# Two transformer layers: two feed-forwards around a three-branch gated sequence mixer

A Trainium2 kernel in Tile, and a series of changes to it. Each change is traced through the code, then its result is given.

The kernel streams all weights from HBM in units of up to four 128-row blocks, splits each unit into a high and a low part (`wh`, `wl`), and forms every weight product as three accumulating matmuls into the `acc` PSUM tiles. Each chunk covers both token or channel halves, and a `done_` method evacuates its PSUM tile when the last unit has been added. The attention and retention work of the mixer is written as generators that `tick` advances one segment at a time between the weight matmuls, so that their small steps fill in among the large ones. Scores are written to PSUM tiles of tag `S`, probabilities to SBUF tiles of tags `an` (two slots) and `af` (one slot), and value products to PSUM tag `U`. Tile derives the semaphores and slot releases from the tile accesses, while the tick order decides which generator is issued first.

## The inputs

The reference program's inputs, by name, type and shape:

~~~text
x: float32 [1, 256, 1024]
positions: int32 [1, 256]
w_in: float32 [2, 1024, 14336]
gate_bias: float32 [2, 3072]
attn_sinks: float32 [2, 16]
w_proj_a: float32 [2, 768, 1024]
w_proj_b: float32 [2, 1024, 1024]
w_proj_c: float32 [2, 1024, 1024]
w_out: float32 [2, 1024, 1024]
ffn1_up: float32 [2, 1024, 5632]
ffn1_down: float32 [2, 2816, 1024]
ffn2_up: float32 [2, 1024, 5632]
ffn2_down: float32 [2, 2816, 1024]
ln1_g: float32 [2, 1024]
ln1_b: float32 [2, 1024]
ln2_g: float32 [2, 1024]
ln2_b: float32 [2, 1024]
ln3_g: float32 [2, 1024]
ln3_b: float32 [2, 1024]
~~~

## The kernel

This version passes the check below.

~~~python
import math
from collections import deque
from contextlib import ExitStack
import numpy as np
import concourse.bass as bass
import concourse.tile as tile
from concourse import mybir
F32 = mybir.dt.float32
F32R = mybir.dt.float32r
BF16 = mybir.dt.bfloat16
I32 = mybir.dt.int32
AF = mybir.ActivationFunctionType
OP = mybir.AluOpType
PS = bass.MemoryType.PSUM
S, D, DEPTH, DFF = 256, 1024, 2, 2816
NA, HB, HC = 12, 16, 8
ALPHA = float(np.float32((2.0 * DEPTH) ** 0.25))
EPS = float(np.float32(1e-5))
NEG = -1e30
AW = 768
OFF_QB = 9 * AW
OFF_KB = OFF_QB + 1024
OFF_CQ = OFF_KB + 256
OFF_CK = OFF_CQ + 512
OFF_CV = OFF_CK + 512
OFF_CG = OFF_CV + 1024
OFF_G = OFF_CG + 1024
NEAR_ORDER = np.concatenate([np.arange(r, 128, 4) for r in range(4)])
HEAD_ORDER = np.array([16 * (n // 32) + n % 16 + 32 * (n % 32 // 16) for n in range(64)])
SWAP = [i ^ 16 for i in range(32)]
def up_cols(j):
    return np.concatenate([np.arange(256 * j, 256 * j + 256), DFF + np.arange(256 * j, 256 * j + 256)])
def a_cols(part, s):
    return part * AW + 256 * s + np.arange(256)
def roped(cols):
    return cols.reshape(-1, 64)[:, HEAD_ORDER].reshape(-1)
def mixer_chunks():
    out = []
    for n in range(2):
        out.append(("cv", n, OFF_CV + 512 * n + np.arange(512)))
    out.append(("cq", 0, roped(OFF_CQ + np.arange(512))))
    out.append(("ck", 0, roped(OFF_CK + np.arange(512))))
    for n in range(2):
        out.append(("bq", n, roped(OFF_QB + 512 * n + np.arange(512))))
    aqk = lambda s, g: out.append(("aqk", (s, g), np.concatenate([roped(a_cols(3 * g, s)), roped(a_cols(3 * g + 1, s))])))
    out.append(("bkv", 0, np.concatenate([roped(OFF_KB + np.arange(128)), OFF_KB + 128 + np.arange(128), a_cols(2, 0)])))
    for n in range(2):
        out.append(("cg", n, OFF_CG + 512 * n + np.arange(512)))
    for s in range(3):
        for g in range(3):
            aqk(s, g)
        if s == 1:
            out.append(("av0", 0, np.concatenate([a_cols(2, 1), a_cols(2, 2)])))
        out.append(("avf", s, np.concatenate([a_cols(5, s), a_cols(8, s)])))
    return out
def k_groups(kt):
    r = kt % 4
    return ([(0, r)] if r else []) + [(k, 4) for k in range(r, kt, 4)]
def plan():
    out = []
    std = lambda n: 512 * n + np.arange(512)
    def ffn(w):
        for j in range(11):
            out.append((w + "_up", "up", j, up_cols(j), 8))
        for n in range(2):
            out.append((w + "_down", "down", n, std(n), 22))
    ffn("ffn1")
    for kind, arg, cols in mixer_chunks():
        out.append(("w_in", kind, arg, cols, 8))
    gate = lambda b, n: out.append(("w_in", "gate", (b, n), OFF_G + 1024 * b + std(n), 8))
    proj = lambda b, n, w, kt: out.append((w, "proj", (b, n), std(n), kt))
    for n in range(2):
        proj(1, n, "w_proj_b", 8)
    for n in range(2):
        gate(1, n)
    for b, w, kt in ((2, "w_proj_c", 8), (0, "w_proj_a", 6)):
        for n in range(2):
            gate(b, n)
            proj(b, n, w, kt)
    for n in range(2):
        out.append(("w_out", "out", n, std(n), 8))
    ffn("ffn2")
    return out
def unit_order():
    p = plan()
    units = [(c, k, n) for c, (_, _, _, _, kt) in enumerate(p) for k, n in k_groups(kt)]
    return p, units
def masks():
    i = np.arange(256)
    near = 128 + NEAR_ORDER[:, None] - i
    far = np.arange(128)[:, None] % 64 - i[:64]
    d = i[128:, None] - i
    ok = [(near >= 0) & (near <= 128), far >= 0, (far >= 0) & (far % 4 == 0), (d >= 0) & (d <= 127)]
    return np.ascontiguousarray(np.where(np.concatenate(ok, axis=1), 0.0, NEG).astype(np.float32))
def decay():
    f = np.float32
    h = np.arange(HC, dtype=f)
    lg = np.log1p(-np.exp2(f(-5.0) - h))
    i = np.arange(256, dtype=f)
    rel = i[None, :] - np.arange(128, dtype=f)[:, None]
    t = np.exp(lg[:, None, None] * np.maximum(rel, f(0.0)))
    t = np.where(rel >= 0, t, f(0.0)) * f(0.125)
    return np.ascontiguousarray(t.transpose(1, 0, 2)).astype(f)
class Kernel:
    PREP = 3
    STAGE = 3
    SLABS = 8
    def __init__(self, ctx, tc, a):
        self.tc, self.nc, self.a = tc, tc.nc, a
        self.ctx = ctx
        pool = lambda n, **k: ctx.enter_context(tc.tile_pool(name=n, **k))
        self.per = pool("per", bufs=1)
        self.wst = pool("wst", bufs=self.STAGE)
        self.whl = pool("whl", bufs=4)
        self.sml = pool("sml", bufs=4)
        self.acc = pool("acc", bufs=4, space=PS)
        self.pt = pool("pt", bufs=1, space=PS)
        self.p1 = pool("p1", bufs=1, space=PS)
        self.tasks, self.fresh = [[], []], []
        self.pairs = []
        self.last = -3
        self.waiting = deque()
        self.now = 0
    def start(self, gen):
        self.fresh.append(gen)
    def queue(self, gen, kind):
        self.waiting.append((self.now + 2, gen, kind))
    def step(self, gens):
        alive = []
        for g in gens:
            try:
                next(g)
                alive.append(g)
            except StopIteration:
                pass
        return alive
    def tick(self, half):
        self.pairs = self.step(self.pairs)
        alive = self.step(self.tasks[half])
        kind = self.waiting and self.waiting[0][0] <= self.now and self.waiting[0][2]
        if kind and {"two": half == 1, "pair": self.now >= self.last + 4, "quad": not self.pairs}[kind]:
            g = self.waiting.popleft()[1]
            next(g)
            (alive if kind == "two" else self.pairs).append(g)
            self.last = self.now
        self.tasks[half] = alive + self.fresh
        self.fresh = []
        self.now += 1
    def busy(self):
        return self.waiting or self.fresh or self.pairs or self.tasks[0] or self.tasks[1]
    def drain(self):
        while self.busy():
            self.tick(0)
            self.tick(1)
    def build_units(self):
        self.chunks, self.units = [], []
        off = 0
        for l in range(DEPTH):
            p, us = unit_order()
            base = len(self.chunks)
            for c, (w, kind, arg, cols, kt) in enumerate(p):
                self.chunks.append(dict(layer=l, gemm=w, kind=kind, arg=arg, kt=kt, left=[0, 0], ps=[None, None],
                                        idx=c))
            for c, k, n in us:
                self.units.append((base + c, k, n, off))
                off += 128 * n * 512
        for c, k, n, _ in self.units:
            self.chunks[c]["left"][0] += 1
            self.chunks[c]["left"][1] += 1
        self.dma_next = 0
        self.hi_next = self.lo_next = 0
        self.staged, self.ready = {}, {}
    def dma_until(self, u):
        while self.dma_next <= min(u, len(self.units) - 1):
            _, _, n, off = self.units[self.dma_next]
            t = self.wst.tile([128, 4, 512], F32, name="ws")
            w = self.a["w"]
            src = bass.AP(tensor=w.tensor, offset=w.offset + off, ap=[[n * 512, 128], [1, n * 512]])
            self.nc.sync.dma_start(t[:, :n].rearrange("p k n -> p (k n)"), src)
            self.staged[self.dma_next] = t
            self.dma_next += 1
    def dma_early(self, v, k):
        _, _, n, off = self.units[v]
        if k == 0:
            self.staged[v] = self.wst.tile([128, 4, 512], F32, name="ws")
            self.ready[v] = tuple(self.whl.tile([128, 4, 512], F32R, name=x) for x in ("wh", "wl"))
            self.dma_next = self.hi_next = self.lo_next = v + 1
        w = self.a["w"]
        self.nc.sync.dma_start(self.staged[v][:, k], bass.AP(tensor=w.tensor, offset=w.offset + off + 512 * k,
                                                             ap=[[n * 512, 128], [1, 512]]))
    def split_early(self, v, ks):
        for k in ks:
            self.split(*(x[:, k] for x in self.ready[v]), self.staged[v][:, k])
        if k == 3:
            self.dma_until(v + self.STAGE)
    def hi_until(self, u):
        while self.hi_next <= min(u, len(self.units) - 1):
            v = self.hi_next
            n = self.units[v][2]
            self.dma_until(v)
            wh = self.whl.tile([128, 4, 512], F32R, name="wh")
            wl = self.whl.tile([128, 4, 512], F32R, name="wl")
            self.ready[v] = (wh, wl)
            self.nc.scalar.activation(wh[:, :n], self.staged[v][:, :n], AF.Copy)
            self.hi_next += 1
    def lo_until(self, u):
        self.hi_until(u)
        while self.lo_next <= min(u, len(self.units) - 1):
            v = self.lo_next
            n = self.units[v][2]
            ws = self.staged.pop(v)
            wh, wl = self.ready[v]
            self.nc.vector.tensor_tensor(wl[:, :n], ws[:, :n], wh[:, :n].bitcast(F32), op=OP.subtract)
            self.lo_next += 1
            self.dma_until(v + self.STAGE)
    def mm_unit(self, u, t, mid=None, tick=False):
        nc = self.nc
        c, k0, n, _ = self.units[u]
        ch = self.chunks[c]
        if ch["ps"][t] is None:
            ch["ps"][t] = self.acc.tile([128, 512], F32, name="acc")
        ps = ch["ps"][t]
        wh, wl = self.ready[u]
        if k0 == 0 and t == 0:
            if ch["kind"] == "avf" and ch["arg"] == 2:
                assert self.b_done == 4
                self.queue_yT(1, 8)
            elif ch["kind"] == "gate" and ch["arg"] == (2, 0):
                self.queue_yT(2, 8)
            elif ch["kind"] == "gate" and ch["arg"] == (0, 0):
                self.drain()
                self.queue_yT(0, 6)
        ch["left"][t] -= 1
        parts = self.parts(ch, t)
        for i, (c0, c1, f) in enumerate(parts):
            for k in range(n):
                if mid and k == n // 2:
                    mid()
                pairs = f(k0 + k, wh[:, k], wl[:, k])
                for j, (a, b) in enumerate(pairs):
                    first = k0 + k == 0 and i == 0 and j == 0
                    last = ch["left"][t] == 0 and k == n - 1 and j == 2
                    nc.tensor.matmul(ps[:, c0:c1], a, b, start=first, stop=last, skip_group_check=len(parts) > 1)
        if tick:
            self.tick(t)
        if ch["left"][t] == 0:
            getattr(self, "done_" + ch["kind"])(ch, t, ps)
            ch["ps"][t] = None
    def parts(self, ch, t):
        kind = ch["kind"]
        def pairs(k):
            if kind == "down":
                return self.hT[0][:, k], self.hT[1][:, k]
            if kind in ("proj", "out"):
                hi, lo = (self.mT if kind == "out" else self.yT[ch["arg"][0]])[k // 4]
                return hi[:, k % 4], lo[:, k % 4]
            return self.xT[0][:, k], self.xT[1][:, k]
        def tokens(i, order, c0=0, c1=512):
            def f(k, wh, wl):
                h, l = (order(v, i) for v in pairs(k))
                return (l, wh[:, c0:c1]), (h, wl[:, c0:c1]), (h, wh[:, c0:c1])
            return f
        def channels(b):
            def f(k, wh, wl):
                h, l = pairs(k)
                c = slice(128 * b, 128 * b + 128)
                return (wl[:, c], h), (wh[:, c], l), (wh[:, c], h)
            return f
        nat = lambda v, i: v[:, 128 * i:128 * i + 128]
        if kind in ("cq", "ck", "bq", "aqk", "gate", "proj") or kind == "up" and ch["arg"] > 1 or kind == "bkv" and t == 0:
            return [(256 * b, 256 * b + 256, channels(2 * t + b)) for b in range(2)]
        if kind == "bkv":
            return [(256 * i, 256 * i + 256, tokens(i, nat, 256)) for i in range(2)]
        return [(0, 512, tokens(t, nat))]
    def setup(self):
        nc, a = self.nc, self.a
        self.x = [self.per.tile([128, 1024], F32, name=f"x{t}") for t in range(2)]
        self.ident = self.per.tile([128, 128], F32, name="ident")
        load = lambda t, n: nc.sync.dma_start(self.x[t][:, 512 * n:512 * n + 512],
                                              a["x"][128 * t:128 * t + 128, 512 * n:512 * n + 512])
        nc.scalar.dma_start(self.ident, a["ident"])
        load(0, 0)
        self.dma_early(0, 0)
        load(0, 1)
        for k in range(1, 4):
            self.dma_early(0, k)
        load(1, 0)
        load(1, 1)
        for v in (1, 2):
            for k in range(4):
                self.dma_early(v, k)
        self.dma_until(self.STAGE - 1)
        self.xT = [self.per.tile([128, 8, 256], F32R, name=f"xT{i}") for i in range(2)]
        self.mask = self.per.tile([128, 640], F32, name="mask")
        self.sink = self.per.tile([128, DEPTH, HB], F32, name="sink")
        self.nhalf = self.per.tile([128, 4], F32, name="nhalf")
        nc.vector.memset(self.nhalf, -0.5)
        self.cos = self.per.tile([128, 256], F32, name="cos")
        self.sin = self.per.tile([128, 256], F32, name="sin")
        self.gbias = self.per.tile([128, DEPTH, 3, 8], F32, name="gbias")
        self.st = [self.per.tile([128, 2, 6], F32, name=f"st{t}") for t in range(2)]
    def warm_up(self, n):
        if n == 6:
            self.zero = self.fp.tile([128, 512], BF16, name="zero")
            self.nc.vector.memset(self.zero, 0.0)
            self.warm = self.p1.tile([128, 512], F32, name="S", bufs=2)
        for _ in range(n):
            self.nc.tensor.matmul(self.warm, self.zero[:, :128], self.zero, start=True, stop=True)
    def late_setup(self):
        nc, a, p = self.nc, self.a, self.fp
        sk, ps = a["attn_sinks"], a["pos"]
        pos = p.tile([128, 256], I32, name="pos")
        freq = p.tile([128, 2], F32, name="freq")
        for _ in range(4):
            yield
        q = nc.sync
        q.dma_start(pos, bass.AP(tensor=ps.tensor, offset=ps.offset, ap=[[0, 128], [1, 256]]))
        q.dma_start(freq, a["freq"])
        q.dma_start(self.gbias.rearrange("p l b n -> p (l b n)"), a["gate_bias"])
        q.dma_start(self.sink, bass.AP(tensor=sk.tensor, offset=sk.offset, ap=[[0, 128], [HB, DEPTH], [1, HB]]))
        q.dma_start(self.mask, a["mask"])
        for _ in range(6):
            yield
        ang = p.tile([128, 256], F32, name="ang")
        n = p.tile([128, 256], F32, name="n")
        nc.vector.tensor_copy(n, pos)
        nc.vector.tensor_scalar(ang, n, freq[:, 0:1], None, op0=OP.mult)
        yield
        nc.vector.tensor_scalar(n, ang, float(1.0 / (2.0 * math.pi)), None, op0=OP.mult)
        nc.vector.tensor_scalar(n, n, 12582912.0, None, op0=OP.add)
        nc.vector.tensor_scalar(n, n, 12582912.0, None, op0=OP.subtract)
        yield
        rest = 2.0 * math.pi
        for bits in (7, 7, 7, 24):
            u = 2.0 ** (math.floor(math.log2(rest)) - bits + 1)
            part = round(rest / u) * u if bits == 24 else math.floor(rest / u) * u
            rest -= part
            nc.vector.scalar_tensor_tensor(ang, n, -float(part), ang, op0=OP.mult, op1=OP.add)
        yield
        lim = 3.1415925
        nc.vector.tensor_scalar(ang, ang, lim, -lim, op0=OP.min, op1=OP.max)
        nc.scalar.activation(self.sin, ang, AF.Sin, scale=freq[:, 1:2])
        nc.vector.tensor_scalar(n, ang, -1.0, None, op0=OP.mult)
        nc.vector.tensor_tensor(ang, ang, n, op=OP.max)
        yield
        nc.vector.tensor_scalar(ang, ang, -1.0, math.pi / 2.0, op0=OP.mult, op1=OP.add)
        nc.scalar.activation(self.cos, ang, AF.Sin)
        yield
    def load_gain(self, queue, which, l, tiles):
        self.g, self.b = tiles
        for t, n in ((self.g, "g"), (self.b, "b")):
            v = self.a[f"ln{which}_{n}"]
            queue.dma_start(t, bass.AP(tensor=v.tensor, offset=v.offset + l * D, ap=[[0, 128], [1, D]]))
    def split(self, hi, lo, ps):
        self.nc.scalar.activation(hi, ps, AF.Copy)
        self.nc.vector.tensor_tensor(lo, ps, hi.bitcast(F32), op=OP.subtract)
    def x_transposes(self, t, js=(0, 1)):
        nc = self.nc
        for j in js:
            pool, tag, n = ((self.pt, "T", 1), (self.p1, "S", 2))[j]
            ps = pool.tile([128, 4, 128], F32, name=tag, bufs=n)
            for k in range(4):
                c = 512 * j + 128 * k
                nc.tensor.transpose(ps[:, k], self.x[t][:, c:c + 128], self.ident)
            sl = lambda v: v[:, 4 * j:4 * j + 4, 128 * t:128 * t + 128]
            self.split(sl(self.xT[0]), sl(self.xT[1]), ps)
    def residual(self, t, n, ps, scale):
        nc = self.nc
        xs = self.x[t][:, 512 * n:512 * n + 512]
        nc.vector.scalar_tensor_tensor(xs, xs, scale, ps, op0=OP.mult, op1=OP.add)
        nc.vector.bn_stats(self.st[t][:, n], xs)
    def norm(self, t, eps):
        nc = self.nc
        mv = self.sml.tile([128, 2], F32, name="mv")
        nc.vector.bn_aggr(mv, self.st[t])
        rs = self.sml.tile([128, 1], F32, name="rs")
        nc.vector.tensor_scalar(rs, mv[:, 1:2], eps, None, op0=OP.add)
        nc.gpsimd.tensor_tensor(rs, rs, self.nhalf[:, 0:1], op=OP.pow)
        for n in range(2):
            sl = slice(512 * n, 512 * n + 512)
            xs = self.x[t][:, sl]
            nc.vector.scalar_tensor_tensor(xs, xs, mv[:, 0:1], self.g[:, sl], op0=OP.subtract, op1=OP.mult)
            nc.vector.scalar_tensor_tensor(xs, xs, rs, self.b[:, sl], op0=OP.mult, op1=OP.add)
    def done_up(self, ch, t, ps):
        nc, j = self.nc, ch["arg"]
        if j > 1:
            if t == 0:
                self.sa = self.fp.tile([128, 512], F32, name="sa", bufs=2)
                nc.scalar.activation(self.sa, ps, AF.Silu)
                return
            h = self.fp.tile([128, 2, 256], F32, name="h", bufs=2)
            nc.vector.tensor_tensor(h, self.sa, ps, op=OP.mult)
            self.split(self.hT[0][:, 2 * j:2 * j + 2], self.hT[1][:, 2 * j:2 * j + 2], h)
            return
        sa = self.fp.tile([128, 512], F32, name="sa", bufs=2)[:, :256]
        nc.scalar.activation(sa, ps[:, :256], AF.Silu)
        if t == 0:
            self.h = self.fp.tile([128, 2, 256], F32, name="h", bufs=2)
        nc.vector.tensor_tensor(self.h[:, t], sa, ps[:, 256:], op=OP.mult)
        if t == 1:
            self.start(self.h_transposes(j, self.h))
    def h_transposes(self, j, h):
        nc = self.nc
        ps = self.pt.tile([128, 2, 256], F32, name="T")
        for b in range(2):
            for t in range(2):
                nc.tensor.transpose(ps[:, b, 128 * t:128 * t + 128], h[:, t, 128 * b:128 * b + 128], self.ident)
        self.split(self.hT[0][:, 2 * j:2 * j + 2], self.hT[1][:, 2 * j:2 * j + 2], ps)
        yield
    def done_down(self, ch, t, ps):
        n = ch["arg"]
        self.residual(t, n, ps, 2.0 * ALPHA)
        if n == 1:
            self.norm(t, 4.0 * EPS)
    def rope(self, dst, ps):
        nc = self.nc
        n = ps.shape[1]
        t1, t2 = (self.mp.tile([128, 2, 256], F32, name="rt", bufs=3)[:, :n] for _ in range(2))
        trig = lambda v: v[:, None, :].to_broadcast([128, n, 256])
        nc.vector.stream_shuffle(t2, ps, SWAP)
        nc.vector.tensor_tensor(t1, ps, trig(self.cos), op=OP.mult)
        nc.vector.tensor_tensor(t2, t2, trig(self.sin), op=OP.mult)
        dst(t1, t2)
    def roped(self, half, ps, slab, order="nat"):
        dst = slab[:, 2 * half:2 * half + 2]
        ps = ps.rearrange("p (b t) -> p b t", b=2)
        def add(t1, t2):
            if order == "nat":
                self.nc.vector.tensor_tensor(dst, t1, t2, op=OP.add)
                return
            for b in range(2):
                if order == "quad":
                    v = lambda x: x[:, b].rearrange("p (a c) -> p c a", c=4)
                    d = dst[:, b].rearrange("p (c a) -> p c a", c=4)
                else:
                    v = lambda x: x[:, b].rearrange("p (t a c) -> p t c a", t=2, c=4)
                    d = dst[:, b].rearrange("p (t c a) -> p t c a", t=2, c=4)
                self.nc.vector.tensor_tensor(d, v(t1), v(t2), op=OP.add)
        self.rope(add, ps)
    def new_slab(self):
        return self.mp.tile([128, 4, 256], F32, name="slab", bufs=self.SLABS)
    def new_y(self, form="p (t c) -> p t c", n=2):
        d = dict(zip("bt" if n == 8 else "tc", (n, 2048 // n)))
        return self.mp.tile([128, 2048], F32, name="y", bufs=3).rearrange(form, **d)
    def done_aqk(self, ch, t, ps):
        s, g = ch["arg"]
        if t == 0:
            self.aqk[s, g] = self.new_slab()
        self.roped(t, ps, self.aqk[s, g], "quad" if g else "nat" if t else "near")
    def done_av0(self, ch, t, ps):
        if t == 0:
            self.vn = self.mp.tile([128, 2, 2, 256], F32, name="vn")
        self.nc.scalar.activation(self.vn[:, :, t], ps.rearrange("p (s c) -> p s c", s=2), AF.Copy)
    def done_avf(self, ch, t, ps):
        nc, s = self.nc, ch["arg"]
        if t == 0:
            self.vf[s] = self.mp.tile([128, 4, 256], F32, name="va", bufs=2)
            self.stage = self.new_slab().rearrange("p (t g) c -> p t g c", t=2)
        nc.scalar.activation(self.stage[:, t], ps.rearrange("p (g c) -> p g c", g=2), AF.Copy)
        for r in range(4):
            for g in range(2):
                p0 = 64 * g + 32 * t
                nc.gpsimd.dma_start(self.vf[s][p0:p0 + 32, r], self.stage[r::4, t, g])
        if t == 1:
            self.queue(self.a_quad(s), "quad")
    def done_bkv(self, ch, t, ps):
        nc = self.nc
        if t == 1:
            self.y[0] = self.new_y("p (b t) -> p b t", 8)
            nc.scalar.activation(self.y[0][:, 6:8], ps.rearrange("p (t c) -> p t c", t=2), AF.Copy)
            for n in range(2):
                for b in range(4):
                    self.queue(self.b_pair(n, b), "pair")
            return
        self.kb = self.mp.tile([128, 2, 256], F32, name="kb")
        self.vb = self.mp.tile([128, 2, 128], F32, name="vb")
        def add(t1, t2):
            for n in range(2):
                r = slice(64 * n, 64 * n + 64)
                for e in range(2):
                    nc.vector.tensor_tensor(self.kb[64 * e:64 * e + 64, n], t1[r, 0], t2[r, 0], op=OP.add)
        self.rope(add, ps[:, None, :256])
        vT = self.mp.tile([128, 512], F32, name="rt", bufs=3)
        nc.scalar.activation(vT[:, :256], ps[:, 256:], AF.Copy)
        self.start(self.vb_task(vT))
    def vb_task(self, vT):
        nc = self.nc
        ps = self.pt.tile([128, 2, 128], F32, name="T")
        for t in range(2):
            nc.tensor.transpose(ps[:, t], vT[:, 128 * t:128 * t + 128], self.ident)
        nc.scalar.activation(self.vb, ps, AF.Copy)
        yield
    def probs(self, spare=False):
        p = self.far_probs() if spare else self.mp.tile([128, 768], F32, name="an", bufs=2)
        return p[:, :768].rearrange("p (e k) -> p e k", e=2)
    def far_probs(self):
        return self.mp.tile([128, 1024], F32, name="af")
    def two_S(self):
        return [self.p1.tile([128, 512], F32, name="S", bufs=2) for _ in range(2)]
    def transpose_p(self, P, lo, hi, spare=False):
        nc = self.nc
        ps = self.p1.tile([128, 512], F32, name="S", bufs=2) if spare else self.pt.tile([128, 512], F32, name="T")
        for i in range(lo, hi):
            nc.tensor.transpose(ps[:, 128 * (i - lo):128 * (i - lo) + 128], P[:, 128 * i:128 * i + 128], self.ident)
        nc.scalar.activation(P[:, 128 * lo:128 * hi], ps[:, :128 * (hi - lo)], AF.Copy)
    def pair_scores(self, q, k):
        Sp = self.two_S()
        for t in range(2):
            for e in range(2):
                r = slice(64 * e, 64 * e + 64)
                self.nc.tensor.matmul(Sp[e][:, 128 * t:128 + 256 * t], q[r, 128 * t:128 * t + 128],
                                      k[r, :128 * t + 128], start=True, stop=True)
        return Sp
    def masked(self, P, Sp, mask, mx):
        self.nc.vector.tensor_tensor_reduce(out=P, in0=Sp, in1=mask, op0=OP.add, op1=OP.max, scale=1.0, scalar=-3e38,
                                            accum_out=mx)
    def exp(self, P, nm, den):
        self.nc.scalar.activation(P, P, AF.Exp, bias=nm, scale=0.125, accum_out=den)
    TILES = (slice(0, 128), slice(128, 384))
    def near_scores(self, s, b, stat):
        nc = self.nc
        k = self.aqk[s, 0]
        Sp = self.pair_scores(k[:, b], k[:, 2 + b])
        P = self.probs()
        mx = self.sml.tile([128, 2, 2], F32, name="mx")
        for e in range(2):
            for t in range(2):
                self.masked(P[:, e, self.TILES[t]], Sp[e][:, self.TILES[t]], self.mask[:, 128 - 128 * t:256], mx[:, t, e:e + 1])
        nc.vector.tensor_scalar(stat[:, 0, :, 2 * b:2 * b + 2], mx, -0.125, None, op0=OP.mult)
        for e in range(2):
            h = 2 * b + e
            for t in range(2):
                self.exp(P[:, e, self.TILES[t]], stat[:, 0, t, h:h + 1], stat[:, 1, t, h:h + 1])
        return P
    def far_scores(self, s, stat):
        nc = self.nc
        Sp = self.two_S()
        for b in range(2):
            for rp in range(2):
                for g in range(2):
                    k = self.aqk[s, g + 1]
                    c0 = 256 * b + 128 * rp + 64 * g
                    for e in range(2):
                        for c in range(2):
                            r = slice(64 * e, 64 * e + 64)
                            tq = slice(64 * (2 * rp + c), 64 * (2 * rp + c) + 64)
                            nc.tensor.matmul(Sp[e][64 * c:64 * c + 64, c0:c0 + 64], k[r, b, tq], k[r, 2 + b, tq],
                                             start=True, stop=True)
        P = self.far_probs()
        mx = self.sml.tile([128, 2, 4], F32, name="fx")
        for b in range(2):
            for e in range(2):
                h = 2 * b + e
                for rp in range(2):
                    c0 = 256 * b + 128 * rp
                    self.masked(P[:, 256 * h + 128 * rp:256 * h + 128 * rp + 128], Sp[e][:, c0:c0 + 128],
                                self.mask[:, 256:384], mx[:, rp, h:h + 1])
        nc.vector.tensor_scalar(stat[:, 0], mx, -0.125, None, op0=OP.mult)
        for h in range(4):
            for rp in range(2):
                self.exp(P[:, 256 * h + 128 * rp:256 * h + 128 * rp + 128], stat[:, 0, rp, h:h + 1], stat[:, 1, rp, h:h + 1])
        return P
    def a_quad(self, s):
        nc = self.nc
        new = lambda n: self.sml.tile([128, 2, 2, 4], F32, name=n, bufs=2)
        near, far, moved, f, w = (new(n) for n in ("near", "far", "moved", "af", "aw"))
        places = [(slice(32 * r, 32 * r + 32), t, slice(64 * (r % 2) + 32 * t, 64 * (r % 2) + 32 * t + 32), r // 2)
                  for r in range(4) for t in range(2)]
        P = []
        for b in range(2):
            P.append(self.near_scores(s, b, near))
            yield
            yield
        for rows, t, to, rp in places:
            nc.gpsimd.tensor_copy(moved[to, :, rp], near[rows, :, t])
        F = self.far_scores(s, far)
        yield
        yield
        top = self.sml.tile([128, 2, 4], F32, name="top", bufs=2)
        nc.vector.tensor_tensor(top, moved[:, 0], far[:, 0], op=OP.min)
        for g, x in enumerate((moved, far)):
            nc.vector.tensor_tensor(f[:, g], top, x[:, 0], op=OP.subtract)
        nc.scalar.activation(f, f, AF.Exp)
        for g, x in enumerate((moved, far)):
            nc.vector.tensor_tensor(w[:, g], f[:, g], x[:, 1], op=OP.mult)
        nc.vector.tensor_tensor(top, w[:, 0], w[:, 1], op=OP.add)
        nc.vector.reciprocal(top, top)
        for g in range(2):
            nc.vector.tensor_tensor(f[:, g], f[:, g], top, op=OP.mult)
        fn = self.sml.tile([128, 2, 4], F32, name="fn", bufs=2)
        for rows, t, to, rp in places:
            nc.scalar.activation(fn[rows, t], f[to, 0, rp], AF.Copy)
        yield
        yield
        for b in range(2):
            for e in range(2):
                for t in range(2):
                    sl = P[b][:, e, self.TILES[t]]
                    nc.scalar.activation(sl, sl, AF.Copy, scale=fn[:, t, 2 * b + e:2 * b + e + 1])
        for h in range(4):
            for rp in range(2):
                sl = F[:, 256 * h + 128 * rp:256 * h + 128 * rp + 128]
                nc.scalar.activation(sl, sl, AF.Copy, scale=f[:, 1, rp, h:h + 1])
        yield
        yield
        for x, n in ((P[0], 6), (P[1], 6), (F, 8)):
            x = x.rearrange("p e k -> p (e k)") if n == 6 else x
            self.transpose_p(x, 0, 4)
            self.transpose_p(x, 4, n, spare=True)
            yield
        yield
        self.a_values(s, P, F)
    def a_values(self, s, P, F):
        nc = self.nc
        U = self.p1.tile([128, 2, 256], F32, name="U")
        near = self.y[0][:, 6:8] if s == 0 else self.vn[:, s - 1]
        mm = lambda out, v, p, first, last: nc.tensor.matmul(out, v, p, start=first, stop=last, skip_group_check=True)
        for b in range(2):
            head = lambda e: (U[64 * e:64 * e + 64, b], slice(64 * (2 * b + e), 64 * (2 * b + e) + 64), P[b][:, e],
                              F[:, 256 * (2 * b + e):256 * (2 * b + e) + 256])
            for e in range(2):
                u, v, p, _ = head(e)
                mm(u.rearrange("p (r t a) -> p t r a", r=4, t=2), near[:, 0, v], p[:, 0:256], True, False)
            for e in range(2):
                u, v, p, _ = head(e)
                mm(u.rearrange("p (r t a) -> p t r a", r=4, t=2)[:, 1], near[:, 1, v], p[:, 256:384], False, False)
            for r in range(4):
                for e in range(2):
                    u, v, _, p = head(e)
                    mm(u[:, 64 * r:64 * r + 64], self.vf[s][:, r, v], p[:, 64 * r:64 * r + 64], False, r == 3)
        nc.scalar.activation(self.y[0][:, 2 * s:2 * s + 2].rearrange("p b (a r) -> p b r a", r=4),
                             U.rearrange("p b (r a) -> p b r a", r=4), AF.Copy)
    def done_bq(self, ch, t, ps):
        n = ch["arg"]
        if t == 0:
            self.bq[n] = self.new_slab()
            if n == 0:
                self.y[1] = self.new_y("p (b t) -> p b t", 8)
        self.roped(t, ps, self.bq[n])
    def b_pair(self, n, b):
        nc, l = self.nc, self.layer
        Sp = self.pair_scores(self.bq[n][:, b], self.kb[:, n])
        P = self.b_p[n, b] = self.probs((4 * n + b) % 3 == 2)
        mx, nm, den, es = (self.sml.tile([128, 2, 2], F32, name=x) for x in ("bmx", "bnm", "bden", "bes"))
        h = 8 * n + 2 * b
        for e in range(2):
            sk = self.sink[:, l, h + e:h + e + 1]
            for t in range(2):
                self.masked(P[:, e, self.TILES[t]], Sp[e][:, self.TILES[t]], self.mask[:, 512 - 128 * t:640], mx[:, e, t:t + 1])
            nc.vector.tensor_scalar(mx[:, e], mx[:, e], 0.125, sk, op0=OP.mult, op1=OP.max)
        nc.vector.tensor_scalar(nm, mx, -1.0, None, op0=OP.mult)
        for e in range(2):
            sk = self.sink[:, l, h + e:h + e + 1]
            for t in range(2):
                self.exp(P[:, e, self.TILES[t]], nm[:, e, t:t + 1], den[:, e, t:t + 1])
            nc.scalar.activation(es[:, e], mx[:, e], AF.Exp, bias=sk, scale=-1.0)
        yield
        yield
        nc.vector.tensor_tensor(den, den, es, op=OP.add)
        nc.vector.reciprocal(den, den)
        for e in range(2):
            for t in range(2):
                sl = P[:, e, self.TILES[t]]
                nc.scalar.activation(sl, sl, AF.Copy, scale=den[:, e, t:t + 1])
        yield
        yield
        x = P.rearrange("p e k -> p (e k)")
        self.transpose_p(x, 0, 4)
        yield
        self.transpose_p(x, 4, 6)
        if b % 2 == 0:
            return
        yield
        U = self.p1.tile([128, 2, 256], F32, name="U")
        v = self.vb[:, :, 64 * n:64 * n + 64]
        for i in range(2):
            p = self.b_p[n, b - 1 + i]
            for j in range(2):
                for e in range(2):
                    u = U[64 * e:64 * e + 64, i]
                    nc.tensor.matmul(u[:, 128 * j:], v[:, j], p[:, e, 256 * j:256 + 128 * j], start=j == 0, stop=j == 1,
                                     skip_group_check=True)
        nc.scalar.activation(self.y[1][:, 4 * n + b - 1:4 * n + b + 1], U, AF.Copy)
        self.b_done += 1
    def done_cq(self, ch, t, ps):
        if t == 0:
            self.cqk = [self.new_slab(), None]
        self.roped(t, ps, self.cqk[0])
    def done_ck(self, ch, t, ps):
        if t == 0:
            self.cqk[1] = self.new_slab()
        self.roped(t, ps, self.cqk[1])
        if t == 1:
            for p in range(HC // 2):
                self.queue(self.c_pair(p), "two")
            self.dec = []
            for i in range(2):
                d = self.new_slab()
                self.nc.gpsimd.dma_start(d, self.a["decay"][:, 4 * i:4 * i + 4])
                self.dec.append(d)
    def done_cg(self, ch, t, ps):
        nc, n = self.nc, ch["arg"]
        assert self.c_done >= 4 * n + 4
        z = self.mp.tile([128, 512], F32, name="rt", bufs=3)
        nc.scalar.activation(z, ps, AF.Silu)
        y = self.y[2][:, t, 512 * n:512 * n + 512]
        nc.vector.tensor_tensor(y, y, z, op=OP.mult)
    def done_cv(self, ch, t, ps):
        n = ch["arg"]
        if n == 0 and t == 0:
            self.y[2] = self.new_y()
        if t == 0:
            self.cv[n] = self.mp.tile([128, 4, 256], F32, name="va", bufs=2).rearrange("p (t a) c -> p t (a c)", t=2)
        self.nc.scalar.activation(self.cv[n][:, t], ps, AF.Copy)
    def c_pair(self, p):
        nc = self.nc
        Sp = self.two_S()
        Q, K = ([x[64 * e:64 * e + 64, p] for e in range(2)] for x in self.cqk)
        for e in range(2):
            nc.tensor.matmul(Sp[e][:, 0:256], K[e][:, 0:128], Q[e], start=True, stop=True)
        for e in range(2):
            nc.tensor.matmul(Sp[e][:, 256:384], K[e][:, 128:256], Q[e][:, 128:256], start=True, stop=True)
        A = self.probs(p == 2)
        for e in range(2):
            h = 2 * p + e
            dec = self.dec[h // 4][:, h % 4]
            nc.vector.tensor_tensor(A[:, e, 0:256], Sp[e][:, 0:256], dec, op=OP.mult)
            nc.vector.tensor_tensor(A[:, e, 256:384], Sp[e][:, 256:384], dec[:, 0:128], op=OP.mult)
        yield
        yield
        U = self.p1.tile([128, 2, 2, 128], F32, name="U")
        for e in range(2):
            h = 2 * p + e
            v = self.cv[h // 4][:, :, 128 * (h % 4):128 * (h % 4) + 128]
            nc.tensor.matmul(U[:, 0, e], A[:, e, 0:128], v[:, 0], start=True, stop=True)
            nc.tensor.matmul(U[:, 1, e], A[:, e, 128:256], v[:, 0], start=True, stop=False)
            nc.tensor.matmul(U[:, 1, e], A[:, e, 256:384], v[:, 1], start=False, stop=True)
        st = self.sml.tile([128, 4, 6], F32, name="cst", bufs=2)
        mv = self.sml.tile([128, 4, 2], F32, name="cmv", bufs=2)
        r = self.y[2].rearrange("p t (h d) -> p t h d", d=128)[:, :, 2 * p:2 * p + 2]
        nc.scalar.activation(r, U, AF.Copy)
        yield
        for i in range(4):
            nc.vector.bn_stats(st[:, i], r[:, i // 2, i % 2])
            nc.vector.bn_aggr(mv[:, i], st[:, i:i + 1])
        rs = self.sml.tile([128, 4], F32, name="crs", bufs=2)
        nc.vector.tensor_scalar(rs, mv[:, :, 1], EPS, None, op0=OP.add)
        nc.gpsimd.tensor_tensor(rs, rs, self.nhalf, op=OP.pow)
        yield
        for i in range(4):
            nc.vector.tensor_scalar(r[:, i // 2, i % 2], r[:, i // 2, i % 2], mv[:, i, 0:1], rs[:, i:i + 1],
                                    op0=OP.subtract, op1=OP.mult)
        self.c_done = 2 * p + 2
        yield
    def pair(self):
        return tuple(self.mp.tile([128, 4, 256], F32R, name="slab", bufs=self.SLABS) for _ in range(2))
    def queue_yT(self, br, nb):
        self.yT[br] = {}
        for half in range(2):
            self.tasks[half].append(self.yT_task(br, range(2 * half, nb, 4)))
    def yT_task(self, br, blocks):
        nc = self.nc
        for b in blocks:
            if b // 4 not in self.yT[br]:
                self.yT[br][b // 4] = self.pair()
            if br == 2:
                ps = self.pt.tile([128, 2, 256], F32, name="T")
                for i in range(2):
                    for t in range(2):
                        nc.tensor.transpose(ps[:, i, 128 * t:128 * t + 128],
                                            self.y[br][:, t, 128 * (b + i):128 * (b + i) + 128], self.ident)
            else:
                ps = self.y[br][:, b:b + 2]
            hi, lo = self.yT[br][b // 4]
            self.split(hi[:, b % 4:b % 4 + 2], lo[:, b % 4:b % 4 + 2], ps)
            yield
    def done_gate(self, ch, t, ps):
        nc, (br, n) = self.nc, ch["arg"]
        g = self.mp.tile([128, 512], F32, name="rt", bufs=3)
        self.gate[n, t] = g
        for i in range(2):
            sl = slice(256 * i, 256 * i + 256)
            b = 4 * n + 2 * t + i
            nc.scalar.activation(g[:, sl], ps[:, sl], AF.Sigmoid, bias=self.gbias[:, ch["layer"], br, b:b + 1])
        if br == 1:
            m = self.m[:, 2 * n + t]
            nc.vector.tensor_tensor(m, m, g, op=OP.mult)
    def done_proj(self, ch, t, ps):
        nc, (br, n) = self.nc, ch["arg"]
        if br == 1 and n == 0 and t == 0:
            self.m = self.mp.tile([128, 2048], F32, name="y", bufs=3).rearrange("p (n c) -> p n c", n=4)
        m = self.m[:, 2 * n + t]
        if br == 1:
            nc.scalar.activation(m, ps, AF.Copy)
            return
        g = self.gate[n, t]
        nc.vector.tensor_tensor(g, ps, g, op=OP.mult)
        nc.vector.tensor_tensor(m, m, g, op=OP.add)
        if br == 0:
            if t == 0:
                self.mT.append(self.pair())
            hi, lo = self.mT[n]
            self.split(hi[:, 2 * t:2 * t + 2], lo[:, 2 * t:2 * t + 2], m.rearrange("p (b t) -> p b t", b=2))
            if n == 1 and t == 1:
                self.load_gain(self.nc.gpsimd, 2, ch["layer"], [self.mp.tile([128, 1024], F32, name="slab", bufs=self.SLABS)
                                                for _ in range(2)])
    def done_out(self, ch, t, ps):
        n = ch["arg"]
        self.residual(t, n, ps, ALPHA)
        if n == 1:
            self.norm(t, EPS)
    def open_phase(self, kind, l):
        es = ExitStack()
        if kind == "ffn":
            self.fp = es.enter_context(self.tc.tile_pool(name="ffn", bufs=1, reuse_waits="tile"))
            self.hT = [self.fp.tile([128, 22, 256], F32R, name=f"hT{i}") for i in range(2)]
        else:
            self.mp = es.enter_context(self.tc.tile_pool(name="mix", bufs=1, reuse_waits="tile"))
            self.layer = l
            self.aqk, self.vf, self.y, self.bq = {}, {}, {}, {}
            self.b_p, self.cv, self.yT, self.gate = {}, {}, {}, {}
            self.b_done = 0
            self.mT = []
        return es
    def run(self):
        self.build_units()
        self.setup()
        W = 3
        which = {"ffn1": 1, "mix": 2, "ffn2": 3}
        phases = []
        for u, (c, _, _, _) in enumerate(self.units):
            ph = (self.chunks[c]["layer"], self.phase_name(c))
            if not phases or phases[-1][0] != ph:
                phases.append([ph, u, u])
            phases[-1][2] = u + 1
        for i, ((l, name), s, e) in enumerate(phases):
            es = self.open_phase("mix" if name == "mix" else "ffn", l)
            if i == 0:
                first = s + 1
                self.warm_up(6)
                for j in range(2):
                    self.x_transposes(0, (j,))
                    if j == 0:
                        self.warm_up(3)
                    self.split_early(0, (2 * j, 2 * j + 1))
                self.mm_unit(0, 0, lambda: (self.x_transposes(1), self.split_early(1, range(4))))
                self.mm_unit(0, 1)
                self.split_early(2, range(4))
                self.lo_until(W)
                self.start(self.late_setup())
            else:
                first = s + W
                for u in (s, s + 1):
                    self.mm_unit(u, 0)
                self.mm_unit(s + 2, 0, lambda: (self.x_transposes(1), self.hi_until(s + W)))
                self.lo_until(s + W)
                for j in range(W):
                    self.mm_unit(s + j, 1, tick=True)
                    self.lo_until(s + W + j)
                    self.hi_until(s + W + j + 1)
            for u in range(first, e - W):
                if u == s + 8 and name != "mix":
                    self.load_gain(self.nc.sync, which[name], l, [self.fp.tile([128, 1024], F32, name=f"gain{j}") for j in range(2)])
                self.mm_unit(u, 0, tick=True)
                self.hi_until(u + 3)
                self.mm_unit(u, 1, tick=True)
                self.lo_until(u + 3)
            self.drain()
            for u in range(e - W, e):
                self.mm_unit(u, 0)
                if u == e - 2:
                    self.lo_until(e)
            for j in range(W):
                if j == W - 1:
                    self.lo_until(e + 1)
                    if i + 1 < len(phases):
                        self.x_transposes(0)
                    self.lo_until(e + 2)
                self.mm_unit(e - W + j, 1)
            es.close()
        for t in range(2):
            for n in range(2):
                sl = slice(512 * n, 512 * n + 512)
                self.nc.sync.dma_start(self.a["out"][0, 128 * t:128 * t + 128, sl], self.x[t][:, sl])
    def phase_name(self, c):
        g = self.chunks[c]["gemm"]
        return g[:4] if g.startswith("ffn") else "mix"
def build(tc, a):
    with ExitStack() as ctx:
        k = Kernel(ctx, tc, a)
        ctx.enter_context(tc.manual_schedule())
        k.run()
def host_arrays(inputs):
    f = np.float32
    get = lambda n: np.asarray(inputs[n])
    w = []
    for l in range(DEPTH):
        p, us = unit_order()
        mats = {g: get({"ffn1_up": "ffn1_up", "ffn1_down": "ffn1_down"}.get(g, g))[l] for g in {c[0] for c in p}}
        for c, k, n in us:
            g, _, _, cols, _ = p[c]
            u = mats[g][128 * k:128 * (k + n)][:, cols]
            w.append(np.ascontiguousarray(u.reshape(n, 128, 512).transpose(1, 0, 2)).reshape(-1))
    pos = get("positions").astype(np.int32).reshape(S)
    arrays = {
        "x": np.ascontiguousarray(get("x").reshape(S, D)),
        "w": np.concatenate(w),
        "pos": np.ascontiguousarray(pos),
        "freq": freq(),
        "gate_bias": np.ascontiguousarray(get("gate_bias").reshape(DEPTH * 24, 128).T),
        "mask": masks(),
        "decay": decay(),
        "ident": np.eye(128, dtype=f),
    }
    for n in ("attn_sinks", "ln1_g", "ln1_b", "ln2_g", "ln2_b", "ln3_g", "ln3_b"):
        arrays[n] = np.ascontiguousarray(get(n))
    return arrays
def freq():
    inv = np.power(np.float32(10000.0), -np.arange(32, dtype=np.float32) / np.float32(32)).astype(np.float32)
    c = HEAD_ORDER[np.arange(128) % 64]
    return np.ascontiguousarray(np.stack([inv[c % 32], np.where(c < 32, -1.0, 1.0)], axis=1).astype(np.float32))
def kernel(**inputs):
    import concourse.bacc as _bacc
    from concourse.bass_utils import run_bass_kernel_spmd as _run
    nc = _bacc.Bacc("TRN2", target_bir_lowering=False, num_devices=1)
    arrays, aps = {}, {}
    for name, v in host_arrays(inputs).items():
        arrays[f"in_{name}_dram"] = v
        aps[name] = nc.dram_tensor(f"in_{name}_dram", v.shape, mybir.dt.from_np(v.dtype), kind="ExternalInput").ap()
    aps["out"] = nc.dram_tensor("out_0_dram", (1, S, D), F32, kind="ExternalOutput").ap()
    with tile.TileContext(nc) as tc:
        build(tc, aps)
    r = _run(nc, [arrays], core_ids=[0])
    return r.results[0]["out_0_dram"]
~~~

## The check

Each version is built for the chip and then run in the instruction-level simulator with its race detector on. The run must end, and the outputs must be finite and agree with the reference within bounds. A version can fail by a data race (a PSUM bank conflict among them), a semaphore race, a deadlock, NaN or inf, wrong values, a read of memory that it has not written, or a refusal by the build. The simulator fills memory that was never written with NaN and refuses most reads of bytes that still belong to an earlier tile. Tile gives a tile its slot at its first write; tiles of one tag take their slots in the order in which the code first writes them, while other ready work may be reordered; a deadlock over slots is found when the kernel is built.

## Change 1, to the kernel above

~~~diff
--- before.py
+++ after.py
@@ -118,7 +118,6 @@
         self.p1 = pool("p1", bufs=1, space=PS)
         self.tasks, self.fresh = [[], []], []
         self.pairs = []
-        self.last = -3
         self.waiting = deque()
         self.now = 0
     def start(self, gen):
@@ -138,11 +137,10 @@
         self.pairs = self.step(self.pairs)
         alive = self.step(self.tasks[half])
         kind = self.waiting and self.waiting[0][0] <= self.now and self.waiting[0][2]
-        if kind and {"two": half == 1, "pair": self.now >= self.last + 4, "quad": not self.pairs}[kind]:
+        if kind == "quad" and not self.pairs or kind and kind != "quad" and half == 1:
             g = self.waiting.popleft()[1]
             next(g)
             (alive if kind == "two" else self.pairs).append(g)
-            self.last = self.now
         self.tasks[half] = alive + self.fresh
         self.fresh = []
         self.now += 1
@@ -468,9 +466,6 @@
         if t == 1:
             self.y[0] = self.new_y("p (b t) -> p b t", 8)
             nc.scalar.activation(self.y[0][:, 6:8], ps.rearrange("p (t c) -> p t c", t=2), AF.Copy)
-            for n in range(2):
-                for b in range(4):
-                    self.queue(self.b_pair(n, b), "pair")
             return
         self.kb = self.mp.tile([128, 2, 256], F32, name="kb")
         self.vb = self.mp.tile([128, 2, 128], F32, name="vb")
@@ -571,11 +566,10 @@
             P.append(self.near_scores(s, b, near))
             yield
             yield
+        F = self.far_scores(s, far)
+        yield
         for rows, t, to, rp in places:
-            nc.gpsimd.tensor_copy(moved[to, :, rp], near[rows, :, t])
-        F = self.far_scores(s, far)
-        yield
-        yield
+            nc.vector.tensor_copy(moved[to, :, rp], near[rows, :, t])
         top = self.sml.tile([128, 2, 4], F32, name="top", bufs=2)
         nc.vector.tensor_tensor(top, moved[:, 0], far[:, 0], op=OP.min)
         for g, x in enumerate((moved, far)):
@@ -589,19 +583,17 @@
             nc.vector.tensor_tensor(f[:, g], f[:, g], top, op=OP.mult)
         fn = self.sml.tile([128, 2, 4], F32, name="fn", bufs=2)
         for rows, t, to, rp in places:
-            nc.scalar.activation(fn[rows, t], f[to, 0, rp], AF.Copy)
-        yield
+            nc.vector.tensor_copy(fn[rows, t], f[to, 0, rp])
         yield
         for b in range(2):
             for e in range(2):
                 for t in range(2):
                     sl = P[b][:, e, self.TILES[t]]
-                    nc.scalar.activation(sl, sl, AF.Copy, scale=fn[:, t, 2 * b + e:2 * b + e + 1])
+                    nc.vector.tensor_scalar(sl, sl, fn[:, t, 2 * b + e:2 * b + e + 1], None, op0=OP.mult)
         for h in range(4):
             for rp in range(2):
                 sl = F[:, 256 * h + 128 * rp:256 * h + 128 * rp + 128]
                 nc.scalar.activation(sl, sl, AF.Copy, scale=f[:, 1, rp, h:h + 1])
-        yield
         yield
         for x, n in ((P[0], 6), (P[1], 6), (F, 8)):
             x = x.rearrange("p e k -> p (e k)") if n == 6 else x
@@ -655,14 +647,12 @@
                 self.exp(P[:, e, self.TILES[t]], nm[:, e, t:t + 1], den[:, e, t:t + 1])
             nc.scalar.activation(es[:, e], mx[:, e], AF.Exp, bias=sk, scale=-1.0)
         yield
-        yield
         nc.vector.tensor_tensor(den, den, es, op=OP.add)
         nc.vector.reciprocal(den, den)
         for e in range(2):
             for t in range(2):
                 sl = P[:, e, self.TILES[t]]
-                nc.scalar.activation(sl, sl, AF.Copy, scale=den[:, e, t:t + 1])
-        yield
+                nc.vector.tensor_scalar(sl, sl, den[:, e, t:t + 1], None, op0=OP.mult)
         yield
         x = P.rearrange("p e k -> p (e k)")
         self.transpose_p(x, 0, 4)
@@ -705,6 +695,10 @@
         nc.scalar.activation(z, ps, AF.Silu)
         y = self.y[2][:, t, 512 * n:512 * n + 512]
         nc.vector.tensor_tensor(y, y, z, op=OP.mult)
+        if n == 1 and t == 1:
+            for i in range(2):
+                for b in range(4):
+                    self.queue(self.b_pair(i, b), "pair")
     def done_cv(self, ch, t, ps):
         n = ch["arg"]
         if n == 0 and t == 0:
~~~

The change starts `"two"` and `"pair"` generators only on half 1, queues the `b_pair` generators from `done_cg` instead of `done_bkv`, shortens the waits in `a_quad` and `b_pair`, and moves several copies and scalings to `nc.vector`. Two things are to be checked: whether each `P` in `b_p` keeps its slot until its value matmuls have read it, and whether `b_done` is 4 at the assert in `mm_unit`.

Number ticks from the half-1 tick before the queuing `done_cg`, as 0. `self.queue` stores `self.now + 2` with `now` already 1, so entries are due at 3 and start at half-1 ticks 4, 6, ..., 18. A pair started at T scales at T+1, transposes at T+2 and T+3, and for odd `b` issues value matmuls at T+4. By `4 * n + b`, pairs 2 and 5 take `af`, the others `an`.

Pairs 0 and 1 are read at tick 10, where `self.pairs = self.step(self.pairs)` precedes `next(g)` for pair 3. Pair 4, at 12, takes the other freed `an` slot. Pairs 2 and 3 are read at 14, before pair 5 takes `af`; pair 6 reuses pair 3's slot, and pair 7 starts at 18 after pairs 4 and 5 are read. The first `a_quad` starts only when `self.pairs` is empty, so after pairs 6 and 7 are read at 22. Every slot is read before reuse.

`self.b_done += 1` runs at ticks 10, 14, 18 and 22. Twelve chunks separate `cg` 1 from `avf` 2, each two units of two ticks, so the assert comes after tick 48 and finds 4.

Verdict: it passes the check.

Result: the version passed the check.

## Change 2, on top of change 1

~~~diff
--- before.py
+++ after.py
@@ -265,11 +265,12 @@
                 return (wl[:, c], h), (wh[:, c], l), (wh[:, c], h)
             return f
         nat = lambda v, i: v[:, 128 * i:128 * i + 128]
+        quad = lambda v, i: v.rearrange("p (a c) -> p c a", c=4)[:, 2 * i:2 * i + 2]
         if kind in ("cq", "ck", "bq", "aqk", "gate", "proj") or kind == "up" and ch["arg"] > 1 or kind == "bkv" and t == 0:
             return [(256 * b, 256 * b + 256, channels(2 * t + b)) for b in range(2)]
         if kind == "bkv":
             return [(256 * i, 256 * i + 256, tokens(i, nat, 256)) for i in range(2)]
-        return [(0, 512, tokens(t, nat))]
+        return [(0, 512, tokens(t, quad if kind == "avf" else nat))]
     def setup(self):
         nc, a = self.nc, self.a
         self.x = [self.per.tile([128, 1024], F32, name=f"x{t}") for t in range(2)]
@@ -450,15 +451,13 @@
             self.vn = self.mp.tile([128, 2, 2, 256], F32, name="vn")
         self.nc.scalar.activation(self.vn[:, :, t], ps.rearrange("p (s c) -> p s c", s=2), AF.Copy)
     def done_avf(self, ch, t, ps):
-        nc, s = self.nc, ch["arg"]
+        s = ch["arg"]
         if t == 0:
             self.vf[s] = self.mp.tile([128, 4, 256], F32, name="va", bufs=2)
-            self.stage = self.new_slab().rearrange("p (t g) c -> p t g c", t=2)
-        nc.scalar.activation(self.stage[:, t], ps.rearrange("p (g c) -> p g c", g=2), AF.Copy)
-        for r in range(4):
+        for c in range(2):
             for g in range(2):
-                p0 = 64 * g + 32 * t
-                nc.gpsimd.dma_start(self.vf[s][p0:p0 + 32, r], self.stage[r::4, t, g])
+                self.nc.scalar.activation(self.vf[s][64 * g:64 * g + 64, 2 * t + c],
+                                          ps[64 * c:64 * c + 64, 256 * g:256 * g + 256], AF.Copy)
         if t == 1:
             self.queue(self.a_quad(s), "quad")
     def done_bkv(self, ch, t, ps):
@@ -485,8 +484,10 @@
             nc.tensor.transpose(ps[:, t], vT[:, 128 * t:128 * t + 128], self.ident)
         nc.scalar.activation(self.vb, ps, AF.Copy)
         yield
-    def probs(self, spare=False):
-        p = self.far_probs() if spare else self.mp.tile([128, 768], F32, name="an", bufs=2)
+    def probs(self):
+        i = self.n_probs % 3
+        self.n_probs += 1
+        p = self.far_probs() if i == 2 else self.mp.tile([128, 768], F32, name="an", bufs=2)
         return p[:, :768].rearrange("p (e k) -> p e k", e=2)
     def far_probs(self):
         return self.mp.tile([128, 1024], F32, name="af")
@@ -593,7 +594,7 @@
         for h in range(4):
             for rp in range(2):
                 sl = F[:, 256 * h + 128 * rp:256 * h + 128 * rp + 128]
-                nc.scalar.activation(sl, sl, AF.Copy, scale=f[:, 1, rp, h:h + 1])
+                nc.vector.tensor_scalar(sl, sl, f[:, 1, rp, h:h + 1], None, op0=OP.mult)
         yield
         for x, n in ((P[0], 6), (P[1], 6), (F, 8)):
             x = x.rearrange("p e k -> p (e k)") if n == 6 else x
@@ -632,7 +633,7 @@
     def b_pair(self, n, b):
         nc, l = self.nc, self.layer
         Sp = self.pair_scores(self.bq[n][:, b], self.kb[:, n])
-        P = self.b_p[n, b] = self.probs((4 * n + b) % 3 == 2)
+        P = self.b_p[n, b] = self.probs()
         mx, nm, den, es = (self.sml.tile([128, 2, 2], F32, name=x) for x in ("bmx", "bnm", "bden", "bes"))
         h = 8 * n + 2 * b
         for e in range(2):
@@ -714,7 +715,7 @@
             nc.tensor.matmul(Sp[e][:, 0:256], K[e][:, 0:128], Q[e], start=True, stop=True)
         for e in range(2):
             nc.tensor.matmul(Sp[e][:, 256:384], K[e][:, 128:256], Q[e][:, 128:256], start=True, stop=True)
-        A = self.probs(p == 2)
+        A = self.probs()
         for e in range(2):
             h = 2 * p + e
             dec = self.dec[h // 4][:, h % 4]
@@ -813,7 +814,7 @@
             self.layer = l
             self.aqk, self.vf, self.y, self.bq = {}, {}, {}, {}
             self.b_p, self.cv, self.yT, self.gate = {}, {}, {}, {}
-            self.b_done = 0
+            self.b_done = self.n_probs = 0
             self.mT = []
         return es
     def run(self):
~~~

The change computes `avf` chunks in `quad` token order and copies them from PSUM straight into `vf`, makes `probs` rotate over `an` and `af` by `n_probs`, and scales `F` on `nc.vector`. Two things are to be checked: whether `done_avf` puts each token where `a_values` reads it, and whether the slots for `P[0]`, `P[1]` and `F` can be held together in every `a_quad`.

`quad` turns 256 tokens into four classes of 64 and keeps classes 2t and 2t+1. Output partition 64c+a then holds token 4a+2t+c, and `done_avf` copies it to row 64g+a, column 2t+c of `vf`. `a_values` reads class r in that column, so the placement agrees.

The same view goes into `nc.tensor.matmul(ps[:, c0:c1], a, b, ...)` as `a`, the stationary operand. Its free dimensions are 2 entries of step 1 and 64 entries of step 4. Merging them needs an outer step of 64 × 4 = 256, and it is 1. A stationary operand must be a [K, M] pattern with one free dimension; `nat` gives 128 entries of step 1, `quad` gives two dimensions.

The slots hold a second fault. Four `c_pair` and eight `b_pair` calls leave `n_probs` at 12, so the second `a_quad` draws 14 and puts `P[0]` in `af`; `F` needs that single slot before `a_values` reads `P[0]`. The matmul is met first: the first `avf` chunk is traced before any `a_quad` starts, and the build refuses it.

Verdict: the build refuses it.

Result: the version was refused by the build.

~~~text
AssertionError: matmul: the stationary operand (lhsT) lowers to [[2048, 128], [1, 2], [4, 64]], which must be a [K, M] pattern with exactly one free dimension (got 3 dims including the partition dim); slice or rearrange lhsT so its free dims merge (the compiler back end: "RHS AP can only have one free dimension")
  line 927, in kernel: build(tc, aps)
  line 887, in build: k.run()
  line 859, in run: self.mm_unit(u, 0, tick=True)
  line 241, in mm_unit: nc.tensor.matmul(ps[:, c0:c1], a, b, start=first, stop=last, skip_group_check=len(parts) > 1)
~~~

## Change 3, on top of change 1

~~~diff
--- before.py
+++ after.py
@@ -593,7 +593,7 @@
         for h in range(4):
             for rp in range(2):
                 sl = F[:, 256 * h + 128 * rp:256 * h + 128 * rp + 128]
-                nc.scalar.activation(sl, sl, AF.Copy, scale=f[:, 1, rp, h:h + 1])
+                nc.vector.tensor_scalar(sl, sl, f[:, 1, rp, h:h + 1], None, op0=OP.mult)
         yield
         for x, n in ((P[0], 6), (P[1], 6), (F, 8)):
             x = x.rearrange("p e k -> p (e k)") if n == 6 else x
@@ -714,7 +714,7 @@
             nc.tensor.matmul(Sp[e][:, 0:256], K[e][:, 0:128], Q[e], start=True, stop=True)
         for e in range(2):
             nc.tensor.matmul(Sp[e][:, 256:384], K[e][:, 128:256], Q[e][:, 128:256], start=True, stop=True)
-        A = self.probs(p == 2)
+        A = self.probs()
         for e in range(2):
             h = 2 * p + e
             dec = self.dec[h // 4][:, h % 4]
@@ -813,7 +813,7 @@
             self.layer = l
             self.aqk, self.vf, self.y, self.bq = {}, {}, {}, {}
             self.b_p, self.cv, self.yT, self.gate = {}, {}, {}, {}
-            self.b_done = 0
+            self.b_done = self.n_probs = 0
             self.mT = []
         return es
     def run(self):
~~~

The change scales `F` in `a_quad` with `nc.vector.tensor_scalar`, has every `c_pair` call `probs()` without its argument, and sets `n_probs` in `open_phase`. Two things are to be checked: whether an `an` slot's earlier `A` has had its last read issued before a later `c_pair` first writes there, and whether the scaling multiplies each block of `F` by the same column of `f`.

The four `c_pair` entries become due together and start on successive half-1 ticks, 0, 2, 4 and 6. They live in `tasks[1]` and are stepped only on half 1. After `A` is written come two `yield` lines, so the matmuls into `U`, the only reads of `A`, are issued four ticks after each start: 4, 6, 8 and 10.

With `spare` false every `A` takes one of the two `an` slots. At tick 4 `alive = self.step(self.tasks[half])` issues the reads of the first `A` before `next(g)` starts the third; at tick 6 the second is read before the fourth is written. `b_pair` is queued from `cg` 1, after `assert self.c_done >= 4 * n + 4` has seen 8. `probs` does not read `n_probs`, so setting it changes no slot.

The eight blocks `256 * h + 128 * rp` cover the 1024 columns of `F`, each scaled by `f[:, 1, rp, h:h + 1]`, one value per partition, as the activation's `scale` was. `f` was last written on the same engine; Tile tracks that dependency and supplies the semaphore.

Verdict: it passes the check.

Result: the version passed the check.

## Change 4, on top of change 1

~~~diff
--- before.py
+++ after.py
@@ -593,7 +593,7 @@
         for h in range(4):
             for rp in range(2):
                 sl = F[:, 256 * h + 128 * rp:256 * h + 128 * rp + 128]
-                nc.scalar.activation(sl, sl, AF.Copy, scale=f[:, 1, rp, h:h + 1])
+                nc.vector.tensor_scalar(sl, sl, f[:, 1, rp, h:h + 1], None, op0=OP.mult)
         yield
         for x, n in ((P[0], 6), (P[1], 6), (F, 8)):
             x = x.rearrange("p e k -> p (e k)") if n == 6 else x
@@ -632,7 +632,7 @@
     def b_pair(self, n, b):
         nc, l = self.nc, self.layer
         Sp = self.pair_scores(self.bq[n][:, b], self.kb[:, n])
-        P = self.b_p[n, b] = self.probs((4 * n + b) % 3 == 2)
+        P = self.b_p[n, b] = self.probs()
         mx, nm, den, es = (self.sml.tile([128, 2, 2], F32, name=x) for x in ("bmx", "bnm", "bden", "bes"))
         h = 8 * n + 2 * b
         for e in range(2):
~~~

The change scales `F` in `a_quad` with `nc.vector.tensor_scalar` and has every `b_pair` call `probs()` without its argument. Two things are to be checked: whether the scaling multiplies each block of `F` by the same column of `f` before `transpose_p` reads it, and whether each `P` in `b_p` has had its last read issued before a later `b_pair` first writes its `an` slot.

The loop over `h` and `rp` visits eight 128-column blocks of `F` and passes `f[:, 1, rp, h:h + 1]`, the column the activation took as `scale`. A `yield` follows, and `transpose_p` reads `F` in a later step. The multiplication is the same and stands before its reader.

Count ticks from the first `b_pair` start: starts fall at 0, 2, 4, and so on. Pair 1 transposes at 4 and 5 and issues the value matmuls for pairs 0 and 1 at 6. Pair 2's `self.masked` therefore stands at tick 4, while both `an` slots are held. Tile keeps that write waiting and lets ready work on other engines pass.

From tick 4 on, pair 1's work is two `transpose_p` calls through `T`, their copies, the matmuls into `U` from `vb` and both `P` tiles, and the copy of `U`. None reads pair 2, and pair 2's first `T` tile comes after pair 1's. Pair 2's scores hold both `S` slots, which pair 1 no longer needs. So, by the data reads alone, pair 1 finishes, the slots are released, and no circle closes. Pairs 4 and 6 wait on pairs 3 and 5, which likewise read nothing from them.

Verdict: it passes the check.

Result: the version passed the check.
